# A change to a kernel

A Trainium2 kernel in Tile. Each change is traced through the code before it is run; then its result is given, and at the end why.

## The inputs

From the reference program:

~~~python
D_MODEL = 1024
BATCH = 1
SEQ = 2048
DEPTH = 1
DEC_BATCH = 8
DEC_SEQ = 8
PAST_LEN = 8192
PAGE_SIZE = 128
HEAD_DIM = 64
SWA_KV_HEADS = 2
SWA_GROUP = 3
SWA_WINDOW = 128
DIL_HEADS = 6
DIL_PATTERNS = ((128, 1), (512, 4), (2048, 16))
DIL_MAX_WINDOW = 2048
MEM_HEADS = 4
MEM_TOKENS = 256
BLK = 128
ROPE_THETA = 10000.0
EPS = 1e-6
SCALE = HEAD_DIM ** -0.5
Q_A = SWA_KV_HEADS * SWA_GROUP * HEAD_DIM
KV_A = SWA_KV_HEADS * HEAD_DIM
Q_B = DIL_HEADS * HEAD_DIM
KV_B = DIL_HEADS * HEAD_DIM
Q_X = MEM_HEADS * HEAD_DIM
IN_SIZES = (Q_A, KV_A, KV_A, Q_B, KV_B, KV_B, Q_X)
IN_WIDTH = Q_A + 2 * KV_A + Q_B + 2 * KV_B + Q_X
MIX_WIDTH = Q_A + Q_B + Q_X
D_FF = ((8 * D_MODEL + 3 * 256 - 1) // (3 * 256)) * 256
kernel_name = "hymba_swa_sink_dilated_memxattn_decoder_step"
_drawn_inputs = setup_inputs
def setup_inputs(seed: int = 0) -> dict:
    key = jax.random.key(seed)
    ks = jax.random.split(key, 24)
    f32 = jnp.float32
    lb_a = min(SWA_WINDOW, PAST_LEN)
    lb_b = min(DIL_MAX_WINDOW, PAST_LEN)
    def nrm(k, shape, scale=1.0):
        return scale * jax.random.normal(k, shape, f32)
    def gain(k):
        return 1.0 + 0.02 * jax.random.normal(k, (DEPTH, D_MODEL), f32)
    return {
        "x_prompt": nrm(ks[0], (BATCH, SEQ, D_MODEL)),
        "x_sample": nrm(ks[1], (DEC_BATCH, DEC_SEQ, D_MODEL)),
        "cache_swa_k": nrm(ks[2], (DEPTH, DEC_BATCH, lb_a, SWA_KV_HEADS, HEAD_DIM)),
        "cache_swa_v": nrm(ks[3], (DEPTH, DEC_BATCH, lb_a, SWA_KV_HEADS, HEAD_DIM)),
        "cache_dil_k": nrm(ks[4], (DEPTH, DEC_BATCH, lb_b, DIL_HEADS, HEAD_DIM)),
        "cache_dil_v": nrm(ks[5], (DEPTH, DEC_BATCH, lb_b, DIL_HEADS, HEAD_DIM)),
        "cache_mem_k": nrm(ks[6], (DEPTH, DEC_BATCH, MEM_TOKENS, MEM_HEADS, HEAD_DIM)),
        "cache_mem_v": nrm(ks[7], (DEPTH, DEC_BATCH, MEM_TOKENS, MEM_HEADS, HEAD_DIM)),
        "mem_prompt": nrm(ks[8], (BATCH, MEM_TOKENS, D_MODEL)),
        "g_pre_mix": gain(ks[9]),
        "w_in": nrm(ks[10], (DEPTH, D_MODEL, IN_WIDTH), D_MODEL ** -0.5),
        "sinks": nrm(ks[11], (DEPTH, SWA_KV_HEADS, SWA_GROUP)),
        "w_mem_kv": nrm(ks[12], (DEPTH, D_MODEL, 2 * MEM_HEADS * HEAD_DIM), D_MODEL ** -0.5),
        "w_o": nrm(ks[13], (DEPTH, MIX_WIDTH, D_MODEL), MIX_WIDTH ** -0.5),
        "g_post_mix": gain(ks[14]),
        "g_pre_ffn": gain(ks[15]),
        "w_gate": nrm(ks[16], (DEPTH, D_MODEL, D_FF), D_MODEL ** -0.5),
        "w_up": nrm(ks[17], (DEPTH, D_MODEL, D_FF), D_MODEL ** -0.5),
        "w_down": nrm(ks[18], (DEPTH, D_FF, D_MODEL), D_FF ** -0.5),
        "g_post_ffn": gain(ks[19]),
    }
def setup_inputs(seed=0):
    import zlib
    import numpy as np
    out = dict(_drawn_inputs(seed))
    spreads = {}
    factors = {'sinks': 6.486, 'g_post_mix': 3.463, 'g_pre_ffn': 3.414, 'g_post_ffn': 4.909}
    for name, (base, spread) in spreads.items():
        noise = np.random.default_rng([zlib.crc32(name.encode()), seed]).standard_normal(out[name].shape)
        drawn = base * np.exp(spread * noise) if base else spread * noise
        out[name] = __import__('jax').numpy.asarray(drawn.astype(out[name].dtype))
    for name, factor in factors.items():
        out[name] = (out[name] * factor).astype(out[name].dtype)
    return out
~~~

## The kernel

This version passes the check below. Parts that the changes do not touch are left out, as marked.

~~~python
import heapq
from contextlib import ExitStack
import numpy as np
import concourse.bass as bass
import concourse.tile as tile
from concourse import mybir
from concourse._compat import with_exitstack
from concourse.masks import make_identity
F32 = mybir.dt.float32
F32R = mybir.dt.float32r
BF16 = mybir.dt.bfloat16
AF = mybir.ActivationFunctionType
# ... lines 13 to 16 left out
D, SEQ, NB, NS = 1024, 2048, 8, 8
NT = SEQ // 128
TOK = SEQ + NB * NS
KT = D // 128
# ... lines 21 to 26 left out
NKA = 640
# ... lines 28 to 70 left out
def body(ctx, tc, a, o, upto=9, dbg=None):
# ... lines 72 to 74 left out
    cst = ctx.enter_context(tc.tile_pool(name="cst", bufs=1))
# ... lines 76 to 85 left out
    cat = scratch("cat", [TOK, D])
    obs = scratch("obs", [3, SEQ, 6, 66])
    x1s = scratch("x1s", [TOK, D])
    uts = dram.tile([NT + 1, 128, 2, KT, 128], F32, name="uts")
    hts = dram.tile([128, KT, TOK], F32, name="hts")
# ... lines 91 to 97 left out
    gpm = cst.tile([128, KT], F32, name="gpm")
# ... lines 99 to 102 left out
    def rstd(pool, ss, m=128):
        v = pool.tile([128, 1], F32, name="rs_v", bufs=3)
        r = pool.tile([128, 1], F32, name="rs_r", bufs=3)
        nc.gpsimd.tensor_scalar(v[:m], ss, 1.0 / D, EPS, op0=OP.mult, op1=OP.add)
        nc.gpsimd.tensor_tensor(r[:m], v[:m], mhalf[:m], op=OP.pow)
        return r
    class Slots:
# ... lines 110 to 114 left out
        def defer_t(self, steps):
            steps = list(steps)
            self.pend.append(steps)
            def one():
                if steps:
                    steps.pop(0)()
# ... lines 121 to 123 left out
        def flush_t(self, keep=0):
            while len(self.pend) > keep:
                steps = self.pend.pop(0)
                while steps:
                    steps.pop(0)()
# ... lines 129 to 136 left out
    def split_w(raw, hi, lo, g=None):
        if g is None:
            nc.scalar.activation(hi, raw, AF.Copy)
            nc.vector.tensor_sub(lo, raw, hi.bitcast(F32))
        else:
            nc.scalar.activation(hi, raw, AF.Copy, scale=g)
            nc.vector.scalar_tensor_tensor(lo, raw, g, hi.bitcast(F32), op0=OP.mult, op1=OP.subtract)
# ... lines 144 to 159 left out
    def bank(ps, bufs=2):
# ... lines 161 to 174 left out
        nc.tensor.matmul(ps, ul(j), wh(j), start=False, stop=stop)
    class Attn:
        def __init__(self, sb, ps, d_t, d_pv, nS, share, masked):
            self.sb, self.d_t, self.d_pv, self.share, self.masked = sb, d_t, d_pv, share, masked
            self.S = [ps.tile([128, 256], F32, name=f"S{i}", bufs=1) for i in range(nS)]
            self.T = ps.tile([128, 256], F32, name="PT", bufs=1)
            self.q, self.n, self.ns = [], 0, 0
        def step(self, b):
            q = self.q
            q.append(b)
            n = len(q) - 1
            def at(d):
                return q[n - d] if n >= d else None
            bt, bv = at(self.d_t), at(self.d_pv)
            bm, be = (at(1), at(2)) if self.masked else (b, b)
            if bt is not None:
                self.transposes(bt)
            if bv is not None:
                self.pv(bv)
                q[n - self.d_pv] = None
            if b is not None:
                if b.get("pre"):
                    b["pre"]()
                self.scores(b)
            if bm is not None:
                self.maximum(bm)
            if be is not None:
                self.exponentials(be)
            if bt is not None:
                self.evacuate(bt)
            if bv is not None and bv["post"]:
                bv["post"]()
        def scores(self, b):
            b["S"] = ps = self.S[self.ns % len(self.S)][:, :b["nk"]]
            self.ns += 1
            ov = b["oview"](ps)
            nc.tensor.matmul(ov, b["q"], b["k1"], start=True, stop=False)
            nc.tensor.matmul(ov, b["q"], b["k2"], start=False, stop=True)
        def maximum(self, b):
            b["P"] = P = self.sb.tile([128, 256], F32, name="P", bufs=self.d_t + (not self.masked))[:, :b["nk"]]
            if self.masked:
                nc.vector.tensor_tensor_reduce(P, b["S"], b["mask"], -1.0, b["init"], OP.add, OP.min, b["nm"])
            else:
                nc.vector.tensor_reduce(b["nm"], b["S"], axis=AX.X, op=OP.max, negate=True)
        def exponentials(self, b):
            src, scale = (b["P"], -1.0) if self.masked else (b["S"], 1.0)
            nc.scalar.activation(b["P"], src, AF.Exp, bias=b["nm"], scale=scale)
        def transposes(self, b):
            nk = b["nk"]
            b["T"] = pt = self.T[:, :nk]
            for j in range(0, nk, 128):
                nc.tensor.transpose(pt[:, j:j + 128], b["P"][:, j:j + 128], idn)
            self.n += 1
            b["act"] = self.n % self.share[1] < self.share[0]
        def evacuate(self, b):
            PT = b["PT"] = self.sb.tile([128, 256], F32, name="PTs", bufs=self.d_pv - self.d_t + 1)[:, :b["nk"]]
            if b["act"]:
                nc.scalar.activation(PT, b["T"], AF.Copy)
            else:
                nc.vector.tensor_copy(PT, b["T"])
        def pv(self, b):
            out = b["out"]()
            nj = b["nk"] // 128
            for j in range(nj):
                nc.tensor.matmul(out, b["PT"][:, j * 128:(j + 1) * 128], b["v"][j], start=j == 0, stop=j == nj - 1)
    ident_view = lambda ap: ap
    def stack_q(pt, qt):
        return [lambda: nc.scalar.activation(qt, pt, AF.Copy, scale=0.125),
                lambda: nc.vector.scalar_tensor_tensor(qt[64:128], pt[64:128], 0.125, qt[64:128].bitcast(F32),
                                                       op0=OP.mult, op1=OP.subtract)]
    s1 = tc.alloc_tile_pool(name="s1", bufs=2)
    w1 = tc.alloc_tile_pool(name="w1", bufs=1)
    st0 = tc.alloc_tile_pool(name="st0", bufs=1, side="right")
    ps1 = tc.alloc_tile_pool(name="ps1", bufs=2, space=PSUM)
    W1h = w1.tile([128, KT, NKB], F32R, name="W1h")
    W1l = w1.tile([128, KT, NKB], F32R, name="W1l")
    XT, UT, ZX = {}, {}, {}
    def load_x(t, pool=s1):
        x = XT[t] = pool.tile([128, D], F32, name="x", bufs=2 if pool is s1 else 1)
        nc.sync.dma_start(x[:rows(t)], xrows(t))
# ... lines 255 to 270 stand in the diff
            sl.defer(3, lambda: nc.sync.dma_start(uts[t, :, :, :, :m], ut[:, :, :, :m].bitcast(F32)))
    def group1(t, g):
        c0, n, h0 = GB[g]
        m, ut = rows(t), UT[t]
        z = ps1.tile([128, 512], F32, name="z", bufs=3)[:m, :n]
        for j in range(KT):
            kstep(z, lambda j: ut[:, 0, j, :m], lambda j: ut[:, 1, j, :m],
                  lambda j: W1h[:, j, h0:h0 + n], lambda j: W1l[:, j, h0:h0 + n], j, j == 0, j == KT - 1)
            yield
        r0 = t * 128
        def store(zr):
            if g == 0:
                nc.sync.dma_start(qscr[r0:r0 + m, :], zr[:m])
                return
            out, new, sout = ((pdk, knew, sdk), (pdv, vnew, sdv))[g - 1]
            if t < NT:
                nc.sync.dma_start(out[r0:r0 + m, :], zr[:m])
            else:
                nc.sync.dma_start(new, zr[:m])
                for b in range(NB):
                    nc.sync.dma_start(sout[b, 2040:2048, :], zr[b * 8:b * 8 + 8])
        if g < 2:
            zr = s1.tile([128, 384], F32, name="zr", bufs=2)
            s_ = rotary(s1, z, zr[:m].rearrange("p (h d e) -> p h d e", d=1, e=64), t, 6, m)
            for i, f in enumerate(s_):
                sl.defer(1 + i, f)
            sl.defer(6, lambda: store(zr))
        elif g == 2:
            zr = s1.tile([128, 384], F32, name="zr", bufs=2)
            sl.defer(1, lambda: nc.scalar.activation(zr[:m, :n], z, AF.Copy))
            sl.defer(3, lambda: store(zr))
        else:
            zr = ZX[t] = s1.tile([128, 4, 2, 64], F32, name="zx", bufs=4)
            sl.defer(1, lambda: nc.scalar.activation(
                zr[:m], z.rearrange("p (h d e) -> p h d e", d=1, e=64).to_broadcast([m, 4, 2, 64]), AF.Copy))
            if t == NT:
                sl.defer(3, lambda: nc.sync.dma_start(qxs.rearrange("n (h e) -> n h e", e=64), zr[:64, :, 0, :]))
    KKx = s1.tile([128, 4, 256], F32R, name="KKx", bufs=1)
    KLx = s1.tile([128, 4, 256], F32R, name="KLx", bufs=1)
    MV = s1.tile([128, 2, 4, 66], F32, name="MV", bufs=1)
# ... lines 311 to 339 stand in the diff
            for h in range(2):
                transpose_half(x, mt, 128, ps1, h)
                for _ in range(3):
                    yield
            if i == 0:
                x = ldx(1)
            z = ps1.tile([128, 512], F32, name="z", bufs=3)
            for j in range(KT):
                kstep(z, lambda j: mt[:, 0, j, :], lambda j: mt[:, 1, j, :],
                      lambda j: Wmh[:, j, :512], lambda j: Wml[:, j, :512], j, j == 0, j == KT - 1)
                if j % 2:
                    yield
            yield
            mk = s1.tile([128, 4, 2, 64], F32, name="mk", bufs=1)
            mv = s1.tile([128, 384], F32, name="zr", bufs=2)
            nc.scalar.activation(mk, z[:, :256].rearrange("p (h d e) -> p h d e", d=1, e=64).to_broadcast([128, 4, 2, 64]), AF.Copy)
            nc.scalar.activation(mv[:, :256], z[:, 256:], AF.Copy)
            yield
            nc.sync.dma_start(o["p_mem_k"][i * 128:(i + 1) * 128, :].rearrange("p (h e) -> p h e", e=64), mk[:, :, 0, :])
            nc.sync.dma_start(o["p_mem_v"][i * 128:(i + 1) * 128, :], mv[:, :256])
            nc.vector.tensor_copy(MV[:, i, :, 0:64], z[:, 256:].rearrange("p (h e) -> p h e", e=64))
            yield
            pt = bank(ps1)
            for h in range(4):
                nc.tensor.transpose(pt[:, h, :], mk[:, h].rearrange("p d e -> p (d e)"), idn)
            c = slice(i * 128, (i + 1) * 128)
            sl.defer_t([lambda pt=pt, c=c: nc.scalar.activation(KKx[:, :, c], pt, AF.Copy),
                        lambda pt=pt, c=c: nc.vector.tensor_sub(KLx[:, :, c], pt, KKx[:, :, c].bitcast(F32))])
            for _ in range(3):
                yield
    def x_blocks(t):
        qx = ZX.pop(t)
        pt = bank(ps1)
        for h in range(4):
            nc.tensor.transpose(pt[:, h, :], qx[:, h].rearrange("p d e -> p (d e)"), idn)
        qt = s1.tile([128, 4, 128], F32R, name="qxT", bufs=2)
        sl.defer_t(stack_q(pt, qt))
        ob = {}
        nm = s1.tile([128, 4], F32, name="nmx", bufs=2)
        def blk(h):
            def out():
                if h == 0:
                    ob["O"] = ps1.tile([128, 4, 66], F32, name="O", bufs=1)
                return ob["O"][:, h, :]
            def post():
                O = ob["O"]
                r = s1.tile([128, 4, 1], F32, name="rx", bufs=2)
                nc.vector.reciprocal(r, O[:, :, 64:65])
                ox = s1.tile([128, 4, 64], F32, name="ox", bufs=1)
                nc.vector.tensor_mul(ox, O[:, :, 0:64], r.to_broadcast([128, 4, 64]))
                sl.defer(2, lambda: nc.sync.dma_start(cat[t * 128:(t + 1) * 128, 768:1024], ox.rearrange("p h e -> p (h e)")))
            return dict(nk=256, oview=ident_view, q=qt[:, h, :], k1=KKx[:, h, :], k2=KLx[:, h, :],
                        nm=nm[:, h:h + 1],
                        v=[MV[:, i, h, :] for i in range(2)], out=out, post=post if h == 3 else None, pre=sl.flush_t if h == 0 else None)
        xq.extend(blk(h) for h in range(4))
    nc.scalar.dma_start(gpm, a["g_pre_mix"].rearrange("(k p) -> p k", p=128))
    load_x(0)
    RAW0 = {}
    def load_w(g, kk):
        c0, n, h0 = GB[g]
        raw = RAW0[g, kk] = st0.tile([128, 2, 384], F32, name=f"raw{g % 2}{kk}", bufs=1)
        nc.sync.dma_start(raw[:, :, :n], w_in_v[:, kk:kk + 2, c0:c0 + n])
    def split1(g, kk):
        c0, n, h0 = GB[g]
        raw = RAW0.pop((g, kk))
        for j in range(2):
            split_w(raw[:, j, :n], W1h[:, kk + j, h0:h0 + n], W1l[:, kk + j, h0:h0 + n], gpm[:, kk + j:kk + j + 1])
        if g < 2:
            load_w(g + 2, kk)
    for g in range(2):
        for kk in range(0, KT, 2):
            load_w(g, kk)
        if g == 0:
            load_x(1)
            load_x(2, st0)
            UT[2] = st0.tile([128, 2, KT, 128], F32R, name="uT")
            nc.scalar.dma_start(cs[:, :NT].rearrange("p t s e -> p t (s e)"), a["c_cs"][:SEQ].rearrange("(t p) e -> p t e", p=128))
            nc.scalar.dma_start(cs[:64, NT].rearrange("p s e -> p (s e)"), a["c_cs"][SEQ:])
    prep_norm(0)
    sl.flush()
    split1(0, 0)
    prep_T(0, 0)
    sl.flush_t()
    split1(0, 2)
    prep_T(0, 1)
    sl.flush_t()
# ... lines 426 to 431 stand in the diff
            for _ in group1(t, g):
                sl.tick()
                if g == 0 and t < 2 and i in (4, 6):
                    prep_T(t + 1, i // 2 - 2)
                if g == 0 and t == 0 and i == 7:
# ... lines 437 to 445 stand in the diff
                i += 1
    load_x(4)
# ... lines 448 to 465 stand in the diff
    for t in range(3, NT + 1):
        slot = 0
        for g in range(4):
            for _ in group1(t, g):
                sl.tick()
                if mem_alive:
                    try:
                        next(mem)
                    except StopIteration:
                        mem_alive = False
                if slot == 1 and t + 1 <= NT:
                    prep_norm(t + 1)
                if slot in (10, 14) and t + 1 <= NT:
                    prep_T(t + 1, int(slot == 14))
# ... lines 480 to 502 stand in the diff
    KLa = s2a.tile([128, 2, 4, 128], F32R, name="KLa", bufs=1)
    VA = s2a.tile([128, 4, 2, 66], F32, name="VA", bufs=1)
    PZ = dict(ps=ps1, z=ps1, nz=3, nT=2)
    UA = {}
    def load_uT(t):
        m = rows(t)
        UA[t] = s2a.tile([128, 2, KT, 128], F32R, name="uA")
        nc.gpsimd.dma_start(UA[t][:, :, :, :m], uts[t, :, :, :, :m])
    Aq = []
    def a_dense(t, g, ZT):
        m, slot, ut = rows(t), t % 4, UA[t]
        z = PZ["z"].tile([128, 512], F32, name="z", bufs=PZ["nz"])
        c = slice(320 * g, 320 * g + 320)
        for j in range(KT):
            kstep(z[:m, :320], lambda j: ut[:, 0, j, :m], lambda j: ut[:, 1, j, :m],
                  lambda j: WA["h"][:, j, c], lambda j: WA["l"][:, j, c], j, j == 0, j == KT - 1)
            yield
        if g == 0:
            ZT[t] = s2a.tile([128, 8, 2, 64], F32, name="za")
            for i, f in enumerate(rotary(s2a, z[:m, :320], ZT[t][:m, 0:5], t, 5, m)):
                sl.defer(1 + i, f)
            return
        za = ZT[t]
        zv = z[:m, 192:320].rearrange("p (h e) -> p h e", e=64)
        if t < NT:
            vt = VA[:, slot, :, 0:64]
        else:
            vt = s2a.tile([64, 2, 64], F32, name="vs", bufs=1)
        sl.defer(1, lambda: nc.scalar.activation(vt[:m], zv, AF.Copy))
        for i, f in enumerate(rotary(s2a, z[:m, :192], za[:m, 5:8], t, 3, m)):
            sl.defer(1 + i, f)
        def last():
            if t == NT - 1:
                nc.sync.dma_start(o["p_swa_k"].rearrange("p (h e) -> p h e", e=64), za[:, 6:8, 0, :])
                nc.sync.dma_start(o["p_swa_v"].rearrange("p (h e) -> p h e", e=64), vt)
            if t == NT:
                nc.sync.dma_start(qas.rearrange("n (h e) -> n h e", e=64), za[:64, 0:6, 0, :])
                nc.sync.dma_start(kas.rearrange("n (h e) -> n h e", e=64), za[:64, 6:8, 0, :])
                nc.sync.dma_start(vas.rearrange("n (h e) -> n h e", e=64), vt)
                for b in range(NB):
                    nc.sync.dma_start(o["s_swa_k"][b, 120:128, :].rearrange("p (h e) -> p h e", e=64), za[b * 8:b * 8 + 8, 6:8, 0, :])
                    nc.sync.dma_start(o["s_swa_v"][b, 120:128, :].rearrange("p (h e) -> p h e", e=64), vt[b * 8:b * 8 + 8])
        sl.defer(5, last)
    QA = {}
    def a_transposes(t, i, ZT):
        za, slot = ZT[t], t % 4
        pt = bank(PZ["ps"], PZ["nT"])
        for j in range(4):
            nc.tensor.transpose(pt[:, j, :], za[:, 4 * i + j].rearrange("p d e -> p (d e)"), idn)
        if i == 0:
            QA[t] = s2a.tile([128, 6, 128], F32R, name="qa")
            sl.defer_t(stack_q(pt, QA[t][:, 0:4]))
            return
        q = stack_q(pt[:, 0:2], QA[t][:, 4:6])
        def k_hi():
            nc.scalar.activation(KKa[:, :, slot, :], pt[:, 2:4], AF.Copy)
        def k_lo():
            nc.vector.tensor_sub(KLa[:, :, slot, :], pt[:, 2:4], KKa[:, :, slot, :].bitcast(F32))
        sl.defer_t([q[0], k_hi, q[1], k_lo])
        sl.defer(4, lambda: Aq.extend(a_blocks(t, QA.pop(t))))
    def a_gen():
        ZT = {}
        for t in range(NT + 1):
            for g in range(2):
                n = 0
                for _ in a_dense(t, g, ZT):
                    yield 1
                    n += 1
                    if t and n == 6:
                        while len(Aq) > 6 or sl.now < sl.last_t + 3:
                            yield 0
                        a_transposes(t - 1, g, ZT)
            if t + 2 <= NT:
                load_uT(t + 2)
    def a_blocks(t, qa):
        slot = t % 4
        nm = s2a.tile([128, 6], F32, name="nma", bufs=3)
        ob = {}
        def blk(h):
            kv = h // 3
            if t == 0:
                nk, ks, mask, vs = 128, slice(0, 1), masks[:, 128:256], [0]
            elif slot:
                nk, ks, mask, vs = 256, slice(slot - 1, slot + 1), masks[:, 0:256], [slot - 1, slot]
            else:
                nk, ks, mask, vs = 256, slice(0, 4, 3), masks[:, 128:384], [0, 3]
# ... lines 589 to 608 left out
    def b_prep(h):
        st = BH[h] = {}
        c = slice(h * 64, h * 64 + 64)
# ... lines 612 to 619 left out
        def run(n):
# ... lines 621 to 624 left out
            s4 = slice(4 * i, 4 * i + 4)
# ... lines 626 to 641 left out
    def load_V(p, r):
        c = slice(p * 128, p * 128 + 128)
# ... lines 644 to 654 left out
    def b_blocks(h):
# ... lines 656 to 659 left out
        def blk(pi, r, i):
# ... lines 661 to 663 left out
            qs = slice(s0, s0 + r * 127 + 1, r)
# ... lines 665 to 714 left out
    WO, R = {}, {}
    def bcast(pool, name, src, m=128):
        g = pool.tile([128, D], F32, name=name, bufs=1)
        nc.sync.dma_start(g[:m], bass.AP(tensor=src.tensor, offset=src.offset, ap=[[0, m], [1, D]]))
# ... lines 719 to 731 left out
    def load_x3(t):
        X3[t] = R["n"].tile([128, D], F32, name="x3")
        nc.sync.dma_start(X3[t], xrows(t))
    def combine(t):
        b, ct = BST.pop(t), CT[t, 1]
# ... lines 737 to 746 left out
        def s1():
# ... lines 748 to 762 left out
        return [s0, s1, lambda: mul(0, nc.gpsimd), lambda: mul(1, nc.vector), lambda: add(1), lambda: add(0)]
# ... lines 764 to 768 left out
    def cat_T(t, i):
        CTT[t, i] = R["s"].tile([128, 2, 4, 128], F32R, name=f"ctT{i}", bufs=2)
        pt = bank(PZ["ps"], PZ["nT"])
        sl.defer_t(split_T(CT.pop((t, i)), CTT[t, i], 128, pt))
# ... lines 773 to 778 left out
    def h_T(t, h):
        if h == 0:
            HT3[t] = R["n"].tile([128, KT, 128], F32, name="hT3")
        pt = bank(PZ["ps"], PZ["nT"])
        sl.defer_t(h_half(HN[t], HT3[t], 128, pt, h))
        if h == 1:
            sl.defer(3, lambda: nc.sync.dma_start(hts[:, :, t * 128:t * 128 + 128], HT3.pop(t)))
    def norms(t, m, pool, mix, ss, x, gpo, gpre, d):
        x1 = pool.tile([128, D], F32, name="x1")
        h = pool.tile([128, D], F32, name="hn")
        HN[t] = h
        rr = {}
        def sq(hf):
            junk = pool.tile([128, D], BF16, name="junk3")
            nc.scalar.activation(junk[:m, :512], mix[hf][:m], AF.Square, accum_out=ss[:m, hf:hf + 1])
# ... lines 794 to 796 left out
        def stt(hf):
            c = slice(512 * hf, 512 * hf + 512)
            nc.vector.scalar_tensor_tensor(x1[:m, c], mix[hf][:m], rr[0][:m], gpo[:m, c], op0=OP.mult, op1=OP.mult)
        def add(hf):
            c = slice(512 * hf, 512 * hf + 512)
            nc.gpsimd.tensor_add(x1[:m, c], x1[:m, c], x()[:m, c])
        def sq2():
            junk = pool.tile([128, D], BF16, name="junk3")
            nc.sync.dma_start(x1s[t * 128:t * 128 + m, :], x1[:m])
            nc.scalar.activation(junk[:m], x1[:m], AF.Square, accum_out=ss[:m, 2:3])
        def r2():
            rr[1] = rstd(pool, ss[:m, 2:3], m)
        def stt2(hf):
            c = slice(512 * hf, 512 * hf + 512)
# ... lines 811 to 816 left out
    def outproj(t, i):
        ctT = CTT.pop((t, i))
        if i == 0:
            pool, tag, nb = (psz, "z", 2) if t % 3 == 0 and t < NT - 1 else (PZ["ps"], "mix", 4)
            MIX[t] = [pool.tile([128, 512], F32, name=tag, bufs=nb) for _ in range(2)]
        mix = MIX[t]
        for hf in range(2):
            c = slice(512 * hf, 512 * hf + 512)
            for j in range(4):
                if i and hf == 1 and j == 3:
                    ss = R["n"].tile([128, 3], F32, name="ss3", bufs=3)
                    norms(t, 128, R["n"], MIX.pop(t), ss, lambda: X3[t], R["gpo"], R["gpre"], {1: 5, NT - 2: 10, NT - 1: 5}.get(t, 2))(0)
                k = K3[4 * i + j]
                kstep(mix[hf], lambda j: ctT[:, 0, j, :], lambda j: ctT[:, 1, j, :],
                      lambda _: WO["h"][:, k, c], lambda _: WO["l"][:, k, c], j, j == 0 and i == 0, j == 3 and i == 1)
                yield
    def tail_gen():
        R["raw"] = tc.alloc_tile_pool(name="w3r", bufs=2, reuse_waits="tile")
        R["n"] = tc.alloc_tile_pool(name="s3n", bufs=1, side="right", reuse_waits="tile")
        w3 = WO["pool"] = tc.alloc_tile_pool(name="w3", bufs=1, side="right", reuse_waits="tile")
        R["s"] = tc.alloc_tile_pool(name="s3", bufs=1, side="right", reuse_waits="tile")
        WO["h"] = w3.tile([128, KT, D], F32R, name="Woh")
        WO["l"] = w3.tile([128, KT, D], F32R, name="Wol")
        raw = {}
        def ld(i):
            if i < KT:
                raw[i] = R["raw"].tile([128, D], F32, name="w3r", bufs=2)
                nc.sync.dma_start(raw[i], a["w_o"][K3[i] * 128:K3[i] * 128 + 128, :])
        ld(0)
        ld(1)
        load_a(0)
        load_a(1)
        for _ in range(6):
# ... lines 850 to 852 left out
        for i in range(KT):
            hi, lo, rw = WO["h"][:, K3[i]], WO["l"][:, K3[i]], raw.pop(i)
            nc.gpsimd.tensor_copy(hi, rw)
            nc.gpsimd.tensor_sub(lo, rw, hi.bitcast(F32))
            ld(i + 2)
            if i == 4:
                part = outproj(0, 0)
            for _ in range(5):
                if todo and sl.now >= sl.last_t + 3:
                    load_a(todo[0] + 2)
                    cat_T(todo.pop(0), 0)
                if part is not None:
                    next(part, None)
                yield
        for _ in part:
# ... lines 868 to 873 left out
    while pend_x or xq:
        if not xq:
            x_blocks(pend_x.pop(0))
        at1.step(xq.pop(0))
        sl.tick()
        if na < 17:
            na += next(ag)
    for _ in range(2):
# ... lines 882 to 885 left out
    s1.release()
# ... lines 887 to 890 left out
    at = Attn(s2, ps2, 3, 5, 2, (2, 3), True)
# ... lines 892 to 902 left out
    BP[0] = tc.alloc_tile_pool(name="be", bufs=1, reuse_waits="tile")
    prep = b_prep(0)
    prep.pop(0)()
    n = 0
    while prep:
        na += next(ag)
        sl.tick()
        n += 1
        if n > 14 and n % 5 == 0:
            prep.pop(0)()
# ... lines 913 to 915 left out
        if Aq and n % 3 == 0:
            at.step(Aq.pop(0))
    nxt = b_prep(1)
    nxt.pop(0)()
# ... lines 920 to 923 left out
    for h in range(6):
# ... lines 925 to 927 left out
        for n, blk in enumerate(b_blocks(h)):
            todo = [blk]
            acc += 96 / 232
            if acc >= 1 and Aq:
                acc -= 1
                todo.append(Aq.pop(0))
            for x in todo:
# ... lines 935 to 937 left out
                if ag is not None:
                    while na < na0 + (272 - na0) * nslot / 318:
                        r = next(ag, None)
                        if r is None:
# ... lines 942 to 948 left out
                elif tail is None and nslot > n_end + 8 and h == 5:
                    s2a.release()
                    wap.release()
                    tail = tail_gen()
                elif tail is not None:
                    next(tail, None)
            if n > 4 * (8 - len(prep)) + 12 and prep and sl.now >= sl.last_t + 3:
                prep.pop(0)()
            if n == 45:
                nxt = b_prep(h + 2) if h < 4 else []
                if nxt:
                    nxt.pop(0)()
    if dbg:
        print("A end", n_end, nslot, tail is None, len(Aq), ag is None)
    for _ in tail:
        sl.tick()
    for _ in range(5):
# ... lines 966 to 970 left out
    R["raw"].release()
# ... lines 972 to 980 left out
    sfA = tc.alloc_tile_pool(name="sfA", bufs=2, reuse_waits="tile")
    GROUPS = [(0, 768), (768, 640), (1408, 704)]
    CH = [(0, 4), (4, 8), (8, 11), (11, 14), (14, 18), (18, 22)]
    hT = sfA.tile([128, 2, KT, 768], F32R, name="hT", bufs=1)
    class Weights:
        def __init__(self, jobs, load, split, nraw, nw, lag):
            self.jobs, self.load, self.split, self.nraw, self.nw, self.lag = jobs, load, split, nraw, nw, lag
            self.ld = self.sp = self.used = 0
            self.raw, self.w, self.at = {}, {}, {}
        def advance(self):
            n = self.sp
            if n < self.ld and sl.now >= self.at[n] + self.lag:
                if self.jobs[n][0] == "h":
                    if self.used == n:
                        self.split(self.raw.pop(n), *self.jobs[n])
                        self.sp += 1
                        self.used += 1
                elif n < self.used + self.nw:
                    self.w[n] = self.split(self.raw.pop(n), *self.jobs[n])
                    self.sp += 1
            if self.ld < len(self.jobs) and self.ld < self.sp + self.nraw:
                self.raw[self.ld] = self.load(*self.jobs[self.ld])
                self.at[self.ld] = sl.now
                self.ld += 1
        def get(self, n):
            assert self.sp > n, (n, self.sp, self.ld, self.used)
            return self.w[n]
        def done(self, n):
            self.w.pop(n)
            assert self.used == n
# ... lines 1011 to 1013 left out
    for gi in range(3):
        jobs_g += [("h", gi, k) for k in range(KT)] + [("g", x, f) for f in range(NF) for x in range(2)]
    def load_g(kind, x, f):
        raw = sfA.tile([128, KT, 128], F32, name="rawg", bufs=2)
        if kind == "h":
            t0, n = GROUPS[x]
            nc.sync.dma_start(raw.rearrange("p k m -> p (k m)")[:, :n], hts[:, f, t0:t0 + n])
        else:
            nc.sync.dma_start(raw, wgu[x][:, :, f * 128:f * 128 + 128])
        return raw
    def split_g(raw, kind, x, f):
        if kind == "h":
            n = GROUPS[x][1]
            raw, w = raw.rearrange("p k m -> p (k m)")[:, :n], hT[:, :, f, :n]
        else:
            w = sfA.tile([128, 2, KT, 128], F32R, name="wg", bufs=2)
        nc.scalar.activation(w[:, 0], raw, AF.Copy)
        sl.defer(1, lambda: nc.vector.tensor_sub(w[:, 1], raw, w[:, 0].bitcast(F32)))
# ... lines 1032 to 1040 left out
    for t in (1, 2):
        for _ in outproj(t, 0):
# ... lines 1043 to 1052 left out
    for t in range(E + 1):
# ... lines 1054 to 1086 left out
        for part in parts:
            for _ in outproj(*part):
# ... lines 1089 to 1107 left out
    sf = tc.alloc_tile_pool(name="sf", bufs=1, reuse_waits="tile")
    PS = {}
    gpf = bcast(sf, "gpf", a["g_post_ffn"])
    Y = sf.tile([128, 6, D], F32, name="y")
# ... lines 1112 to 1117 left out
    for gi in range(3):
        for ci in range(len(CH)):
            if (gi, ci) == O_AT:
                jobs_d += [("o", ch, k) for ch in range(2) for k in range(KT)]
            jobs_d += down_order(gi, ci)
    def load_d(kind, ch, k):
        raw = sf.tile([128, 512], F32, name="rawd", bufs=3)
        nc.sync.dma_start(raw, a["w_down" if kind == "d" else "w_o"][k * 128:k * 128 + 128, 512 * ch:512 * ch + 512])
        return raw
    def split_d(raw, *job):
        w = sf.tile([128, 2, 512], F32R, name="wd", bufs=5)
        nc.scalar.activation(w[:, 0], raw, AF.Copy)
        sl.defer(1, lambda: nc.vector.tensor_sub(w[:, 1], raw, w[:, 0].bitcast(F32)))
# ... lines 1131 to 1133 left out
    def gu(gi, f):
        t0, nt = GROUPS[gi]
        hn = nt // 2
        for x in range(2):
# ... lines 1138 to 1141 left out
            for hf in range(2):
                c = slice(hf * hn, hf * hn + hn)
                z = psz.tile([128, 512], F32, name="z", bufs=2)[:, :hn]
                for j in range(KT):
                    kstep(z, lambda j: w[:, 0, j, :], lambda j: w[:, 1, j, :],
                          lambda j: hT[:, 0, j, c], lambda j: hT[:, 1, j, c], j, j == 0, j == KT - 1)
# ... lines 1148 to 1150 left out
                else:
# ... lines 1152 to 1155 left out
                    if gi == 2 and hf and f < CH[-1][0]:
                        c2 = slice(c.start, c.stop - 64)
# ... lines 1158 to 1161 left out
    def load_x1(gi, i, pool=None, bufs=1):
        r0 = GROUPS[gi][0] + 128 * i
        m = min(128, TOK - r0)
        X1F[i] = (pool or sf).tile([128, D], F32, name="x1f", bufs=bufs)
        nc.sync.dma_start(X1F[i][:m], x1s[r0:r0 + m, :])
    def down(gi, ci):
# ... lines 1168 to 1171 left out
        for ch in range(2):
            cs_ = slice(512 * ch, 512 * ch + 512)
            n0 = WD.used
            for i in range(nm):
                m = min(128, nt - 128 * i)
                tk = slice(128 * i, 128 * i + m)
# ... lines 1178 to 1205 left out
    def finish(gi, i, m, ch):
# ... lines 1207 to 1210 left out
        cc = [slice(0, 512), slice(512, 1024)]
        def sq():
            junk = sf.tile([128, 512], BF16, name="junkf", bufs=1)
            nc.scalar.activation(junk[:m], y[:, cc[ch]], AF.Square, accum_out=ss[:, ch:ch + 1])
# ... lines 1215 to 1242 left out
    def const(pool, name, m, w, c0=0):
        c = pool.tile([m, w], F32, name=name)
        nc.sync.dma_start(c, a["c_" + name][:, c0:c0 + w])
        return c
    def gen_x(ss):
# ... lines 1248 to 1253 left out
        def ld(b):
            if b < NB:
                K_[b] = ss.tile([128, 2, 256], F32, name="sxk", bufs=2)
                V_[b] = ss.tile([128, 2, 256], F32, name="sxv", bufs=2)
                nc.sync.dma_start(K_[b], a["cache_mem_k"][b].rearrange("(t p) c -> p t c", p=128))
                nc.sync.dma_start(V_[b], a["cache_mem_v"][b].rearrange("(t p) c -> p t c", p=128))
        ld(0)
        for _ in range(3):
# ... lines 1262 to 1265 left out
        for h in range(4):
            p, pr = h // 2, slice(64 * (h % 2), 64 * (h % 2) + 64)
# ... lines 1268 to 1270 left out
        for b in range(NB):
            ld(b + 1)
            k, v = K_.pop(b), V_.pop(b)
# ... lines 1274 to 1301 left out
    def gen_a(ss):
# ... lines 1303 to 1313 left out
        def ld(b):
            if b < NB:
                k = ss.tile([128, 128], F32, name="sak", bufs=2)
                v = ss.tile([128, 128], F32, name="sav", bufs=2)
                vn = ss.tile([8, 128], F32, name="savn", bufs=2)
                nc.sync.dma_start(k, a["cache_swa_k"][b])
                nc.sync.dma_start(v, a["cache_swa_v"][b])
                nc.sync.dma_start(vn, vas[8 * b:8 * b + 8])
                K_[b] = k, v, vn
        ld(0)
        for _ in range(3):
# ... lines 1325 to 1330 left out
        for kv in range(2):
            pr = slice(64 * kv, 64 * kv + 64)
# ... lines 1333 to 1338 left out
        for b in range(NB):
            ld(b + 1)
            k, v, vn = K_.pop(b)
# ... lines 1342 to 1371 left out
    def gen_b(ss):
# ... lines 1373 to 1388 left out
        for _ in range(3):
# ... lines 1390 to 1395 left out
        for _ in range(2):
# ... lines 1397 to 1419 left out
        def fetch():
            if seq:
                c, b, kind, i = key = seq.pop(0)
# ... lines 1423 to 1432 left out
        for _ in range(3):
# ... lines 1434 to 1436 left out
        for b in range(NB):
# ... lines 1438 to 1440 left out
            for n, g in enumerate((0, 2, 1, 3)):
                q0 = Q.pop((b, n))
                next_q(b, n + 1)
                for what in "fnm" if n == 2 else "mnf":
# ... lines 1445 to 1453 left out
                    elif what == "f" or n in (1, 3):
                        RAW.pop(key)
# ... lines 1456 to 1473 left out
            def split(i):
                key = ("v", b, "m", (i - 1) // 2) if 0 < i < 5 else ("v", b, "f", (i - 5) // 2)
                raw = RAW[key][:, (i - 1) % 2] if i else K0[id(vc), b]
                w = parts[i] = ss.tile([128, 2, 384], F32R, name="sbv", bufs=3)
                nc.scalar.activation(w[:, 0], raw, AF.Copy)
                def low():
                    nc.vector.tensor_sub(w[:, 1], raw, w[:, 0].bitcast(F32))
                    if not i:
                        near(kc, b + 1)
                    elif i % 2 == 0:
                        RAW.pop(key)
# ... lines 1485 to 1506 left out
            for (d, s_), (h, _) in zip(dst(1), dst(0)):
# ... lines 1508 to 1512 left out
            for n, i in enumerate(order):
                w = parts.pop(i)
# ... lines 1515 to 1543 left out
    def sample_tail():
        st = PS["st"]
        ct = st.tile([64, D], F32, name="cts")
        nc.sync.dma_start(ct, cat[SEQ:, :])
        x = st.tile([128, D], F32, name="xs")
        nc.sync.dma_start(x[:64], a["x_sample"])
        gpo, gpre = bcast(st, "gpos", a["g_post_mix"], 64), bcast(st, "gpres", a["g_pre_ffn"], 64)
        ctT = st.tile([128, 2, KT, 64], F32R, name="ctTs")
# ... lines 1552 to 1560 left out
        def steps():
            for _ in range(24):
                yield
            trans(ct, ctT, True)
            for _ in range(6):
# ... lines 1566 to 1568 left out
    def o_stream(S):
        _, st, x, gpo, gpre, ctT, trans = S
        ss = st.tile([128, 3], F32, name="sss")
        mix = []
        for ch in range(2):
            z = PS["b"].tile([128, 512], F32, name="pd", bufs=3)
            mix.append(z)
            for k in range(KT):
                n = WD.used
                w = WD.get(n)
                kstep(z[:64], lambda j: ctT[:, 0, j, :], lambda j: ctT[:, 1, j, :], lambda j: w[:, 0], lambda j: w[:, 1],
                      k, k == 0, k == KT - 1)
# ... lines 1581 to 1584 left out
        def end():
            h = HN[NT]
            hs = st.tile([128, KT, 64], F32, name="hTs")
# ... lines 1588 to 1601 left out
    S = {}
    nslot = 0
    def tick():
# ... lines 1605 to 1615 left out
        if n > 60 and n % (4 if n < 968 else 5) == 0 and "done" not in PS:
            if next(sam, 0) == 0:
                PS["done"] = True
                print("sample done", n) if dbg else None
                PS["st"] = tc.alloc_tile_pool(name="st", bufs=1, side="right", reuse_waits="tile")
                S["t"] = sample_tail()
        if "t" in S:
            next(S["t"][0], None)
        if n % 24 == 12 and shifts:
            nc.sync.dma_start(*shifts.pop(0))
    for gi in range(3):
        for ci, (f0, f1) in enumerate(CH):
# ... lines 1628 to 1634 left out
            for f in range(f0, f1):
                for _ in gu(gi, f):
                    tick()
                    if with_o:
                        no += 1
                        if no % 6 == 0 and next(os_, 0) is None:
# ... lines 1641 to 1644 left out
            for _ in down(gi, ci):
                tick()
    sl.flush()
    while shifts:
        nc.sync.dma_start(*shifts.pop(0))
# ... lines 1650 to 1654 left out
INS = {"x_prompt": (SEQ, D), "x_sample": (64, D), "cache_swa_k": (8, 128, 128), "cache_swa_v": (8, 128, 128),
       "cache_dil_k": (8, 2048, 384), "cache_dil_v": (8, 2048, 384), "cache_mem_k": (8, 256, 256),
       "cache_mem_v": (8, 256, 256), "mem_prompt": (256, D), "g_pre_mix": (D,), "w_in": (D, 2048), "sinks": (6,),
       "w_mem_kv": (D, 512), "w_o": (D, D), "g_post_mix": (D,), "g_pre_ffn": (D,), "w_gate": (D, FF),
       "w_up": (D, FF), "w_down": (FF, D), "g_post_ffn": (D,)}
OUTS = {"y_p": (SEQ, D), "y_s": (64, D), "p_swa_k": (128, 128), "p_swa_v": (128, 128), "p_dil_k": (SEQ, 384),
        "p_dil_v": (SEQ, 384), "p_mem_k": (256, 256), "p_mem_v": (256, 256), "s_swa_k": (8, 128, 128),
        "s_swa_v": (8, 128, 128), "s_dil_k": (8, 2048, 384), "s_dil_v": (8, 2048, 384)}
SHAPES = {"y_p": (1, SEQ, D), "y_s": (8, 8, D), "p_swa_k": (1, 1, 128, 2, 64), "p_swa_v": (1, 1, 128, 2, 64),
# ... lines 1664 to 1681 left out
~~~

## The check

Each version is built for the chip and then run in the instruction-level simulator with its race detector on. The run must end, and the outputs must be finite and agree with the reference within bounds. A version can fail by a data race, a semaphore race, a deadlock, NaN or inf, wrong values, a read of memory that it has not written, or a refusal by the build. The simulator fills memory that was never written with NaN and refuses most reads of bytes that still belong to an earlier tile. Tile gives a tile its slot at its first write; tiles of one tag take their slots in the order in which the code first writes them, while other ready work may be reordered; a deadlock over slots is found when the kernel is built.

## Change 1, to the kernel above

~~~diff
--- before.py
+++ after.py
@@ -255,16 +255,18 @@
     w_in_v = a["w_in"].rearrange("(k p) c -> p k c", p=128)
     w_mem_v = a["w_mem_kv"].rearrange("(k p) c -> p k c", p=128)
     GB = [(640, 384, 0), (1024, 384, 384), (1408, 384, 768), (1792, 256, 1152)]
-    def prep_norm(t):
+    def prep_norm(t, junk=None):
         x, m = XT[t], rows(t)
-        if t not in UT:
+        if t not in UT and junk is None:
             UT[t] = s1.tile([128, 2, KT, 128], F32R, name="uT", bufs=2)
-        junk = UT[t][:, 0].rearrange("p k m -> p (k m)")
+        junk = UT[t][:, 0].rearrange("p k m -> p (k m)") if junk is None else junk
         ss = s1.tile([128, 1], F32, name="ss", bufs=3)
         nc.scalar.activation(junk[:m], x[:m], AF.Square, accum_out=ss[:m])
         r = rstd(s1, ss[:m], m)
         sl.defer(3, lambda: nc.vector.tensor_scalar(x[:m], x[:m], r[:m], None, op0=OP.mult))
     def prep_T(t, h):
+        if t not in UT:
+            UT[t] = s1.tile([128, 2, KT, 128], F32R, name="uT", bufs=2)
         ut, m = UT[t], rows(t)
         transpose_half(XT[t], ut, m, ps1, h)
         if h == 1:
@@ -311,29 +313,28 @@
     nc.gpsimd.memset(MV[:, :, :, 64:66], 1.0)
     xq = []
     at1 = Attn(s1, ps1, 1, 2, 1, (1, 2), False)
-    def mem_kv(wap):
-        Wmh = wap.tile([128, KT, NKA], F32R, name="wah")
-        Wml = wap.tile([128, KT, NKA], F32R, name="wal")
+    def mem_kv():
         raw = {}
         def ld(i):
-            raw[i] = s1.tile([128, 320], F32, name="wraw", bufs=2)
+            raw[i] = s1.tile([128, 256], F32, name="wraw", bufs=3)
             k, c = i // 2, 256 * (i % 2)
-            nc.sync.dma_start(raw[i][:, :256], w_mem_v[:, k, c:c + 256])
+            nc.sync.dma_start(raw[i], w_mem_v[:, k, c:c + 256])
         def ldx(i):
             x = s1.tile([128, D], F32, name="xm", bufs=1)
             nc.sync.dma_start(x, a["mem_prompt"][i * 128:(i + 1) * 128, :])
             return x
-        ld(0)
-        ld(1)
+        for i in range(3):
+            ld(i)
         x = ldx(0)
-        for _ in range(6):
-            yield
+        yield
+        Wmh = wap.tile([128, KT, NKA], F32R, name="wah")
+        Wml = wap.tile([128, KT, NKA], F32R, name="wal")
         for i in range(16):
             k, c = i // 2, slice(256 * (i % 2), 256 * (i % 2) + 256)
-            split_w(raw.pop(i)[:, :256], Wmh[:, k, c], Wml[:, k, c])
-            if i + 2 < 16:
-                ld(i + 2)
-            for _ in range(1 + i % 2):
+            split_w(raw.pop(i), Wmh[:, k, c], Wml[:, k, c])
+            if i + 3 < 16:
+                ld(i + 3)
+            for _ in range(1 + (i % 4 > 0)):
                 yield
         for i in range(2):
             mt = s1.tile([128, 2, KT, 128], F32R, name="um", bufs=1)
@@ -426,6 +427,7 @@
     split1(0, 4)
     split1(0, 6)
     prep_norm(1)
+    mem = mem_kv()
     for g in range(4):
         for t in range(3):
             i = 0
@@ -437,9 +439,11 @@
                     prep_norm(2)
                 if g == 1 and t == 0 and i == 0:
                     load_x(3)
-                if g == 3 and t == 1 and i == 0:
-                    prep_norm(3)
-                if g == 3 and t == 2 and i in (1, 4):
+                if g == 2 and t == 2 and i == 6:
+                    prep_norm(3, st0.tile([128, 2, 384], F32, name="raw00", bufs=1).rearrange("p a b -> p (a b)").bitcast(BF16)[:, :D])
+                if g == 3 and t == 0 and i == 0:
+                    next(mem)
+                if g == 3 and t == 1 and i in (2, 5):
                     prep_T(3, i // 4)
                 if g < 3 and t > 0 and i in (1, 5):
                     split1(g + 1, 4 * (t - 1) + 2 * (i // 4))
@@ -448,18 +452,20 @@
     sl.flush()
     st0.release()
     wap = tc.alloc_tile_pool(name="wA", bufs=1, side="right")
-    mem = mem_kv(wap)
     WA, rawA = {}, {}
     def load_A(i):
-        k, c = i // 2, 320 * (i % 2)
-        rawA[i] = s1.tile([128, 320], F32, name="wraw", bufs=2)
-        nc.sync.dma_start(rawA[i], w_in_v[:, k, c:c + 320])
+        k, c = i // 3, 256 * (i % 3)
+        n = min(256, NKA - c)
+        rawA[i] = s1.tile([128, 256], F32, name="wraw", bufs=3)
+        nc.sync.dma_start(rawA[i][:, :n], w_in_v[:, k, c:c + n])
     def split_A(i):
-        k, c = i // 2, slice(320 * (i % 2), 320 * (i % 2) + 320)
+        k, c0 = i // 3, 256 * (i % 3)
+        n = min(256, NKA - c0)
+        c = slice(c0, c0 + n)
         if i == 0:
             WA["h"] = wap.tile([128, KT, NKA], F32R, name="wah")
             WA["l"] = wap.tile([128, KT, NKA], F32R, name="wal")
-        split_w(rawA.pop(i), WA["h"][:, k, c], WA["l"][:, k, c], gpm[:, k:k + 1])
+        split_w(rawA.pop(i)[:, :n], WA["h"][:, k, c], WA["l"][:, k, c], gpm[:, k:k + 1])
     mem_alive = True
     pend_x = [0, 1, 2]
     ia = 0
@@ -480,23 +486,21 @@
                 if slot == 20 and t + 2 <= NT:
                     load_x(t + 2)
                 if not mem_alive:
-                    if slot == 3 and pend_x:
-                        x_blocks(pend_x.pop(0))
-                    if len(pend_x) > 1 and slot == 19:
+                    if slot % 8 == 3 and len(xq) < 5 and len(pend_x) > (slot > 3):
                         x_blocks(pend_x.pop(0))
                     if slot % 8 == 6 or slot % 4 == 2 and len(xq) > 2:
                         at1.step(xq.pop(0) if xq else None)
-                    if ia < 18 and slot % 8 == 0:
+                    if ia < 26 and slot % 8 == 0:
                         if ia >= 2:
                             split_A(ia - 2)
-                        if ia < 16:
+                        if ia < 24:
                             load_A(ia)
                         ia += 1
                 slot += 1
         if t < NT:
             pend_x.append(t)
     sl.flush()
-    assert ia == 18 and not mem_alive
+    assert ia == 26 and not mem_alive
     w1.release()
     s2a = tc.alloc_tile_pool(name="s2a", bufs=2, side="right", reuse_waits="tile")
     KKa = s2a.tile([128, 2, 4, 128], F32R, name="KKa", bufs=1)
~~~

### Trace

1. Hunks in order.
   - `prep_norm(t, junk=None)`: the Square scratch may be passed in; `UT[t]` is then not allocated.
   - `prep_T`: allocates `UT[t]` (s1, tag `uT`, bufs 2) when absent.
   - `mem_kv()`: takes `wap` by closure; `wraw` goes from [128,320]×2 to [128,256]×3; loads come before the first yield; `wah`/`wal` come after it; the yield counts change.
   - `mem = mem_kv()` moves before the g/t loop.
   - Loop: `prep_norm(3, ...)` moves to g=2,t=2,i=6 with a third `raw00` tile as BF16 scratch; `next(mem)` at g=3,t=0,i=0; `prep_T(3)` at g=3,t=1,i=2 and 5.
   - `load_A`/`split_A`: 24 chunks of at most 256 columns instead of 16 of 320.
   - t≥3 loop: the `x_blocks` condition, the `ia` limits and the assert.

2. Scratch tile. Is `raw00` free at g=2,t=2,i=6? The tag `raw{g % 2}{kk}` with kk=0 has held (0,0) and (2,0). `split1(0,0)` reads the first and calls `load_w(2,0)`. The second is read by `split1(g+1, 4*(t-1)+2*(i//4))` at g=1,t=1,i=1, which is `split1(2,0)`; `if g < 2` is then false, so nothing is reloaded. The remaining `split1(3, ...)` calls read `raw1*`. The third tile is therefore first written after all reads of the second. Closed.

3. Its shape: 2·384 F32 is 3072 bytes per partition, which is 1536 BF16; `[:, :D]` takes 1024, or 2048 bytes, matching `x[:m]` with 1024 columns. This needs `bitcast` to rescale the last dimension; every other printed `bitcast` keeps the element size, so the resizing is not shown. A ScalarE Square into a BF16 SBUF junk with an F32 `accum_out` is the form `junk3` uses, and the 4-byte rule in the Trainium skill's PSUM page concerns PSUM writes, not SBUF. The junk is never read. The small remaining doubt is only the view.

4. In `prep_norm`, is `UT[3]` indexed before it exists? `junk = UT[t][:, 0]... if junk is None else junk` evaluates `UT[t]` only when `junk` is None. For t=0,1 the allocation test is unchanged; `UT[2]` is preset from st0. For t≥4, `prep_norm(t+1)` allocates before `prep_T`. No KeyError.

5. `x` for t=3: `load_x(3)` is at g=1,t=0,i=0 and takes x0's slot after `prep_T(0,*)`. `prep_norm(3)` squares it at g=2,t=2,i=6 and defers the scale by 3 ticks. The first transposes are at g=3,t=1,i=2, twelve iterations later, so the scale is traced first. `load_x(4)` comes after the loop and takes x1's slot.

6. `uT` order in s1: UT0, UT1, UT3, UT4. UT3 is first written by the evacuation of `prep_T(3,0)` at g=3,t=1, after `group1(0,3)` made the last reads of UT0. `prep_T(3, i//4)` gives 0 for i=2 and 1 for i=5, so both halves are made and the `uts` store is deferred at h=1. `sl.flush()` follows. Closed, with less slot pressure than before.

7. `wap` closure: the generator body first runs at g=3,t=0,i=0. It does three `ld` and `ldx(0)`, then `yield`. These touch only s1. `wap` is read at the second `next(mem)`, at t=3 slot 0, after `wap = tc.alloc_tile_pool(...)`. The name is assigned in the enclosing body and not inside `mem_kv`, so it resolves.

8. `wraw` slots: `ld(0..2)` fill three; trip i splits i, then loads i+3, so trip 0 loads 3, trip 12 loads 15, and trips 13 to 15 load none. Each fourth tile follows the reads of the one it replaces. All `Wmh[:, 0..7, 0:512]` are written before `kstep` reads `:512`. `load_A` then cycles the same tag only once `mem_alive` is false: at `ia`, chunk ia-2 is split before chunk ia is loaded, so two are live.

9. Column cover: i//3 runs 0..7 and i%3 gives starts 0, 256, 512 with n = 256, 256, 128, summing to 640 = NKA. `WA["h"]` is created at i=0, after the last read of `Wmh` in the same `wah` slot. Every column is written.

10. Does the assert `ia == 26 and not mem_alive` hold? Splits yield 1+2+2+2 per four, 28 in all. Each of the two token blocks yields 6+4+1+1+1+3 = 16, so 32. After the early yield there are 60 yielding calls, and the 61st raises StopIteration: t=4, slot 28. (The old count, 6+24+32 = 62, ended at slot 30.) From t=5, four `slot % 8 == 0` trips per t reach 26 during t=11. The assert holds.

11. `x_blocks` by hand.
    - t=5: `pend_x` is [0,1,2,3,4]. Slot 3: x0, xq 4. Steps at 6 and 10 leave 2. Slot 11: x1, xq 6. Steps at 14 and 18 leave 4. Slot 19: x2, xq 8. Steps at 22 and 26 leave 6; slot 27 is refused by `len(xq) < 5`; slot 30 leaves 5.
    - t=6: slot 2 leaves 4; slot 3: x3, then steps to 4 at slot 18; slot 19: x4.
    - t=7: x5 only, since at slot 19 `pend_x` has one entry. t=8: x6. From there x(t-2) at slot 3 of each t, so t=16 does x14 and x15 stays for the later `while pend_x or xq`.

12. `qxT` and `nmx` have bufs 2. Could a third set be made while two are unread? `len(xq) < 5` leaves at most the four blocks of the newest set, so the older set's `scores` and `exponentials` have been issued; at slot 19 of t=5 the four left are all x1's. Closed by that condition.

13. `zx` has bufs 4: zx4 is first written at the tick of t=5 slot 0, while x0's transposes come at slot 3. Is that a slot cycle? x0's transposes depend on zx0, the identity and a PSUM bank, not on zx4. `z` has three slots and the z of (4,3) is not reused until group (5,2), so PE work up to slot 3 is not blocked. x0's place is the same under the old condition (slot 3 of t=5). zx5 at t=6 slot 0 needs x1, now done at t=5 slot 11. No cycle.

14. New adjacency: `prep_T` at slot 10 and `x_blocks` at slot 11 both take transpose banks with bufs 2; the next user is slot 14. Part of `defer_t` and `bank` is left out. The `pre=sl.flush_t` on h==0 traces `stack_q` before the first `scores`, and by data each bank's evacuation depends only on its transposes and its own destination. No dependency back to a later bank is visible.

15. Memory reuse: st0's last user includes the `raw00` junk write; `st0.release()` precedes `wA`, whose first writes come from `mem` at t=3. s1 grows by 3·1024 − 2·1280 = 512 bytes per partition. The phase's total cannot be formed, as the constants and the rotary temporaries are left out; it is a small remaining risk.

16. Weighing. No ordering or coverage fault was found. The riskiest new access is the `raw00` scratch, closed by `split1(2,0)` being its last reader with `if g < 2` false; the `bitcast` resize and the 512 bytes remain as build doubts. The forecast is a pass, with a build refusal as the likeliest alternative.

Verdict before the run: it passes the check (chance of passing: 87 in 100).

### Result

The version passed the check.

## Why change 1 passed

A near version deadlocked:

~~~text
DeadlockException: Deadlock detected!
Tile zx_1126 (needed by I-1131, InstActivation from kernel.py::306) is waiting for a slot of tag 'zx' (without tag= or offset=, a tile's tag is its name) of pool 's1' (bufs=4); all of that tag's slots are held by zx_594, zx_636, zx_664, zx_878.
If the tiles on a line above must be live at the same time, raise bufs= for their tag or give some of them another tag.
  line 1683, in kernel: with tile.TileContext(nc) as tc:
~~~

From that version to this one:

~~~diff
--- before.py
+++ after.py
@@ -314,7 +314,5 @@
     xq = []
     at1 = Attn(s1, ps1, 1, 2, 1, (1, 2), False)
-    def mem_kv(wap):
-        Wmh = wap.tile([128, KT, NKA], F32R, name="wah")
-        Wml = wap.tile([128, KT, NKA], F32R, name="wal")
+    def mem_kv():
         raw = {}
         def ld(i):
@@ -329,6 +327,7 @@
             ld(i)
         x = ldx(0)
-        for _ in range(6):
-            yield
+        yield
+        Wmh = wap.tile([128, KT, NKA], F32R, name="wah")
+        Wml = wap.tile([128, KT, NKA], F32R, name="wal")
         for i in range(16):
             k, c = i // 2, slice(256 * (i % 2), 256 * (i % 2) + 256)
@@ -336,5 +335,5 @@
             if i + 3 < 16:
                 ld(i + 3)
-            for _ in range(2):
+            for _ in range(1 + (i % 4 > 0)):
                 yield
         for i in range(2):
@@ -429,4 +428,5 @@
     split1(0, 6)
     prep_norm(1)
+    mem = mem_kv()
     for g in range(4):
         for t in range(3):
@@ -442,4 +442,6 @@
                 if g == 2 and t == 2 and i == 6:
                     prep_norm(3, st0.tile([128, 2, 384], F32, name="raw00", bufs=1).rearrange("p a b -> p (a b)").bitcast(BF16)[:, :D])
+                if g == 3 and t == 0 and i == 0:
+                    next(mem)
                 if g == 3 and t == 1 and i in (2, 5):
                     prep_T(3, i // 4)
@@ -451,5 +453,4 @@
     st0.release()
     wap = tc.alloc_tile_pool(name="wA", bufs=1, side="right")
-    mem = mem_kv(wap)
     WA, rawA = {}, {}
     def load_A(i):
@@ -486,7 +487,5 @@
                     load_x(t + 2)
                 if not mem_alive:
-                    if slot == 3 and pend_x:
-                        x_blocks(pend_x.pop(0))
-                    if len(pend_x) > 1 and slot == 19:
+                    if slot % 8 == 3 and len(xq) < 5 and len(pend_x) > (slot > 3):
                         x_blocks(pend_x.pop(0))
                     if slot % 8 == 6 or slot % 4 == 2 and len(xq) > 2:
~~~

The easiest place to break was the four-slot tag `zx`. `zx` of t=0 to 3 fill it. The fifth, of t=4, is written by a deferred ScalarE copy at the tick of t=5, slot 0, and needs the slot that frees only when `x_blocks(0)` transposes `qx`.

In the near version `mem` gave 6 + 32 + 32 = 70 yields, so it ended at t=5, slot 6. The slot-3 call was missed and `x_blocks(0)` came at slot 19. The message fits this count, though it names only the slots: a fifth `zx` activation waits while four earlier tiles hold every slot.

Until the fifth `zx` activation reads the z of (4,3), its bank stays held. Counting the second memory block's z, group (5,1) at slot 8 needs that bank, so in code order TensorE work stands ahead of the transposes. The message does not name this pair.

Here `for _ in range(1 + (i % 4 > 0))` and the single early yield give 28 + 32 calls, ending at t=4, slot 28. `slot % 8 == 3` then puts `x_blocks(0)` at t=5, slot 3, before any group needs that bank. The earlier passing kernel ended at slot 30 and was protected the same way. The rule, one slot per first write in code order, comes from the check and the message.

On a chip. No chip run of this version is shown, and a pass in the simulator leaves that open.

The trace in hindsight. The forecast was right. Step 13, resting on the count in step 10, decided it: the fifth `zx` needs x0's transposes, and these come at t=5, slot 3, before group (5,2) reuses the z of (4,3). That is the tag on which the near version stopped. Recounted: 28 split yields, 16 per token block, end at t=4, slot 28, 26 trips reached during t=11, and 512 bytes of growth.

The run settles the two build doubts: the BF16 `bitcast` view of `raw00` is accepted, and the 512 extra bytes fit. Step 14 rested partly on the left-out parts of `defer_t` and `bank`, and step 15 on a total that could not be formed.

To carry over. When a change lengthens or shortens a generator that gates the consumer of a fixed-slot tag, count its yields to the exact loop slot. Then, where the engines issue in the written order, as under `tc.manual_schedule()` here, check that the consumer is issued before anything on its own engine that needs the waiting write or work written after it on that write's engine, the producer group that needs the PSUM bank held by the waiting write included.
